# A change to a kernel

A Trainium2 kernel in raw Bass. Each change is traced through the code before it is run; then its result is given, and at the end why.

## The inputs

From the reference program:

~~~python
D_MODEL = 1024
BATCH = 1
SEQ = 512
DEPTH = 1
CHUNK = 64
N_META = 16
Q_BLOCK = 128
EPS = 1e-6
NEG_INF = -1e30
ROPE_BASE = 10000.0
FOX_HEADS = 8
FOX_HEAD_DIM = D_MODEL // (2 * FOX_HEADS)
FOX_WIDTH = FOX_HEADS * FOX_HEAD_DIM
MLA_HEADS = 8
MLA_NOPE_DIM = 64
MLA_ROPE_DIM = 32
MLA_V_DIM = D_MODEL // (2 * MLA_HEADS)
MLA_Q_RANK = D_MODEL // 4
MLA_KV_RANK = D_MODEL // 8
MLA_QK_DIM = MLA_NOPE_DIM + MLA_ROPE_DIM
MLA_WIDTH = MLA_HEADS * MLA_V_DIM
D_MIX = FOX_WIDTH + MLA_WIDTH
IN_SPLITS = (FOX_WIDTH, FOX_WIDTH, FOX_WIDTH, FOX_HEADS, FOX_WIDTH,
             MLA_Q_RANK, MLA_KV_RANK, MLA_ROPE_DIM, MLA_WIDTH)
D_IN = sum(IN_SPLITS)
CTX_LEN = 256
GRID_W = 64
D_MIX_2 = D_MODEL
HEAD_DIM = 64
ATT_HEADS = 8
ATT_KV_HEADS = 2
GQA_GROUP = ATT_HEADS // ATT_KV_HEADS
D_ATT = ATT_HEADS * HEAD_DIM
D_ATT_KV = ATT_KV_HEADS * HEAD_DIM
ATT_SCALE = HEAD_DIM ** -0.5
ROPE_THETA = 10000.0
ROPE_PAIRS = HEAD_DIM // 4
RWKV_HEADS = 8
RWKV_HEAD = 64
D_DECAY_LORA = 64
def setup_inputs(seed=0):
    out = dict(first_inputs(seed))
    for name, value in second_inputs(seed + 1).items():
        if name != "x":
            out[name + "_2"] = value
    return out
def setup_inputs(seed=0):
    import zlib
    import numpy as np
    out = dict(_drawn_inputs(seed))
    spreads = {}
    factors = {'q_norm': 4.3,
     'kv_norm': 2.828,
     'ctx_2': 4.161,
     'c_ctx_2': 3.316,
     'b_ada_2': 7.604,
     'q_gain_2': 8.0,
     'k_gain_2': 8.0,
     'decay_up_2': 8.0,
     'iclr_a0_2': 5.594,
     'iclr_up_2': 3.306,
     'k_k_2': 3.521,
     'k_a_2': 3.224,
     'lnx_g_2': 8.0,
     'lnx_b_2': 54.134,
     'ln1_b_2': 2.947,
     'ln2_b_2': 2.918}
    for name, (base, spread) in spreads.items():
        noise = np.random.default_rng([zlib.crc32(name.encode()), seed]).standard_normal(out[name].shape)
        drawn = base * np.exp(spread * noise) if base else spread * noise
        out[name] = __import__('jax').numpy.asarray(drawn.astype(out[name].dtype))
    for name, factor in factors.items():
        out[name] = (out[name] * factor).astype(out[name].dtype)
    return out
~~~

## The kernel

This version passes the check below. Parts that the changes do not touch are left out, as marked.

~~~python
from contextlib import ExitStack
import concourse.bass as bass
from concourse import mybir
F32 = mybir.dt.float32
ALU = mybir.AluOpType
ACT = mybir.ActivationFunctionType
AX = mybir.AxisListType.X
P = 128
D = 1024
KT = D // P
SEQ, META, CTX = 512, 16, 256
QT = SEQ // P
# ... lines 13 to 18 left out
RING = 4
SLOT = KT * 512
BANK = 512
# ... lines 22 to 24 left out
DECAY = 0.6065306597126334
NEG = -1e30
CONST = {}
# ... lines 28 to 35 left out
VEC = {}
# ... lines 37 to 39 left out
    VEC[_name] = (_at, _w)
# ... lines 41 to 79 left out
MAXF = (229344 - 16512) // 4 - RING * SLOT - 64
def place():
    placed, at = [], {}
# ... lines 83 to 85 left out
    for name, size, a, b in sorted(LIVES, key=order):
        off = MAXF - size if name == "xring" else 0
        for o, s in sorted((o, s) for o, s, pa, pb in placed if not (b < pa or pb < a)):
            if off + size <= o:
                break
            off = max(off, o + s)
        placed.append((off, size, a, b))
        at[name] = (off, size)
# ... lines 94 to 130 left out
def unit_list(w):
# ... lines 132 to 136 left out
    part = {"fq": (0, 512), "fk": (512, 512), "fv": (1024, 512), "fgate": (1544, 512), "cqkv": (2056, 416),
# ... lines 138 to 165 left out
def program(nc, w, out):
    at, top = place()
    with ExitStack() as ctx:
        arena = ctx.enter_context(nc.sbuf_tensor("arena", [P, top], F32))
        ring = ctx.enter_context(nc.sbuf_tensor("ring", [P, RING, SLOT], F32))
        PS = ctx.enter_context(nc.psum_tensor("PS", [P, 8 * BANK], F32))
        x1_dram = nc.dram_tensor("x1_scratch", (P, 4 * D), F32, kind="Internal").ap()
        sems = {}
        def sem(name):
            if name not in sems:
                sems[name] = ctx.enter_context(nc.semaphore(name))
            return sems[name]
# ... lines 178 to 181 left out
        def T(name, lo=0, n=None, p=(0, P)):
            off, size = at[name]
            assert lo + (size - lo if n is None else n) <= size, name
            return arena[p[0]:p[1], off + lo:off + (size if n is None else lo + n)]
        def C(name, lo=0, n=None, p=(0, P)):
            off, size = CONST[name]
            return T("const", off + lo, size - lo if n is None else n, p)
# ... lines 189 to 191 left out
        def small(n):
            small_at[0] += n
            assert small_at[0] <= 512
            return T("small", small_at[0] - n, n)
        def bank(b, lo=0, n=BANK, p=(0, P)):
            return PS[p[0]:p[1], b * BANK + lo:b * BANK + lo + n]
        def bc(ap, n):
            return ap.unsqueeze(2).broadcast_to([ap.shape[0], ap.shape[1], n])
        def rep(ap, n):
            return ap.unsqueeze(1).broadcast_to([ap.shape[0], n, ap.shape[1]])
        def unit(i):
# ... lines 203 to 206 left out
            where = ring[:, slot, :] if slot < RING else T("xring", (slot - RING) * SLOT, SLOT)
            return where.rearrange("p (k n) -> p k n", k=k)
        units = unit_list(w)
        U_UP, U_OUT, U_IN2, U_OUT2, U_EXP = 19, 21, 23, 29, 31
        st_sum, st_nmean, st_ss, st_var, st_std, st_rstd, st_nb = (small(6) for _ in range(7))
        mx, nbias, rsum, rinv = (small(32) for _ in range(4))
# ... lines 213 to 218 stand in the diff
        m8 = small(8)
        block = ctx.enter_context(nc.Block())
        phase_n = {}
# ... lines 222 to 242 left out
        def last_read(i):
            if i < U_UP:
                name, j = PROJ1_UNITS[i]
                last = (name, j) if name == "ada" else (name, max(a[2] for a in JOBS if a[1] == name))
                return sem("job_done"), [n for n, a in enumerate(JOBS) if a[1:3] == last][0] + 1
# ... lines 248 to 254 left out
            return sem("job_done"), [n for n, j in enumerate(JOBS) if j[1:3] == LAST_OF_UNIT[i]][0] + 1
        @block.sync
        def _(sp):
            sp.dma_start(T("const"), w["consts"]).then_inc(sem("const_loaded"), 16)
            sp.dma_start(T("vec"), w["vecs"]).then_inc(sem("vec_loaded"), 16)
# ... lines 260 to 276 left out
        def stats_act(act, link, tag, srcs, mean, junk):
            for i, (src, n) in enumerate(srcs):
                if mean:
                    act.wait_ge(sem("nmean_ready"), NMEANS[tag] + i + 1)
                link(act.activation(T(junk, 0, D, (0, n)), src, ACT.Square,
                                    bias=st_nmean[0:n, i:i + 1] if mean else 0.0,
# ... lines 283 to 375 left out
        def att_act(act, kind, base, scale):
            for i in range(32 + 2):
                if i < 32:
# ... lines 379 to 383 left out
                    act.activation(prob[:, g % 2, 0:n], PS[:, (g % 2) * 1024:(g % 2) * 1024 + n], ACT.Exp,
                                   bias=nbias[:, i:i + 1], scale=scale, accum_out=rsum[:, i:i + 1])\
                        .then_inc(sem("probs_ready"), 1)
                if i >= 2:
# ... lines 388 to 395 left out
                    act.activation(d, s, ACT.Copy).then_inc(sem("probT_act"), 1)
# ... lines 397 to 500 left out
        def jobs_pe(pe, phase, before=None):
# ... lines 502 to 520 left out
        vT = T("vT").rearrange("p (j t) -> p j t", t=TOK2)
        wal, gl = T("wal"), T("gl")
        def job_empty(e, is_act, name, i, s):
# ... lines 524 to 530 left out
            if name == "fk":
                for q in range(2):
                    half = (q * 64, q * 64 + 64)
# ... lines 534 to 536 left out
            if name == "ada":
                if i >= 2:
                    e.wait_ge(sem("job_done"), 1 + [n for n, j in enumerate(JOBS) if j[1:3] == ("adac", i - 2)][0])
                return copy(T("adarow", i % 2 * 512, 512), bank(A))
            if name == "adac" and i in PERM:
                half, c = (i % 2 * 64, i % 2 * 64 + 64), i // 2 * 8
# ... lines 543 to 575 left out
        def jobs_empty(e, which, phase, after=None):
# ... lines 577 to 609 left out
        hotT = T("hotT").rearrange("p (b t) -> p b t", b=2)
        xinT = T("xinT").rearrange("p (b k c) -> p b k c", b=2, k=KT)
        kkT = T("kkT").rearrange("p (j t) -> p j t", t=TOK2)
# ... lines 613 to 635 stand in the diff
            return T("scan", j * TOK2, TOK2)
        def rep2(ap, n):
            return ap.unsqueeze(1).broadcast_to([ap.shape[0], n, ap.shape[1], ap.shape[2]])
# ... lines 639 to 650 left out
        def rk_prod(j):
            return T("scan", (4 + j) * 512, 512)
        def kk_sq_all(n):
# ... lines 654 to 693 stand in the diff
            for b, t0, n in ((0, 0, 512), (1, 512, 256)):
                for j in range(4):
                    mm = pe.matmul(bank(b, 0, n, (0, 8)), C("headsum", j * 8, 8), kk_sq(j)[:, t0:t0 + n],
# ... lines 697 to 699 left out
            for j in range(4):
                if j >= 2:
                    pe.wait_ge(sem("kk_ready"), j - 1)
                for b, t0, n in ((0, 0, 512), (1, 512, 256)):
                    mm = pe.matmul(bank(4 + b if j % 2 else b, 0, n), C("headspread", j * P, P, (0, 8)),
# ... lines 705 to 769 stand in the diff
                    pe.wait_ge(sem("rw_out"), j - 1)
                A = 3 * (j % 2)
                pe.wait_ge(sem("rk_prod"), j + 1)
                pe.matmul(bank(A + 1), C("blockones"), rk_prod(j), start=True, stop=True)
                pe.matmul(bank(A + 2), T("gateup", j * P, P), gl[:, 0:512], start=True, stop=True)
                pe.wait_ge(*after("yn_ready"))
                for c in range(8):
                    for q in range(2):
                        mm = pe.matmul(bank(A, c * 64, 64, (q * 64, q * 64 + 64)),
                                       yacc[q * 64:q * 64 + 64, j, c, :], C("ident2", 0, 64, (q * 64, q * 64 + 64)),
                                       start=True, stop=True)
                mm.then_inc(sem("rw_cols"), 1)
        def experts_pe(pe):
            def gather(p):
                pe.wait_ge(sem("hot_ready"), p + 1)
                for half in range(2):
                    if p >= 1:
                        pe.wait_ge(sem("xin_dve" if half else "xin_act"), p)
# ... lines 788 to 856 left out
            for e in range(EXP + 1):
# ... lines 858 to 877 left out
                    gate_up(e, 1, u, 1)
                    u += 2
                if e >= 2 and e % 2 == 0:
# ... lines 881 to 900 stand in the diff
                dve.wait_ge(sem("p_ready"), g + 1)
# ... lines 902 to 909 stand in the diff
                                                   in0=kkT[:, :, tok:tok + 64], scalar=-1.0,
                                                   in1=by("Ee", d), op0=ALU.mult, op1=ALU.mult)
                if g >= 4:
                    for d in range(2):
                        tok = step_tok(g, d) - CTX
                        ins = dve.tensor_tensor(alrt[g % 2][:, 1, 4 * d:4 * d + 4, :], rT[:, :, tok:tok + 64],
                                                by("Ei", d), ALU.mult)
                ins.then_inc(sem("rt_ready"), 1)
# ... lines 918 to 920 left out
            add_offsets(0)
            for j in range(4):
                dve.wait_ge(sem("kk_spread"), j + 1)
# ... lines 924 to 976 stand in the diff
                    .then_inc(sem("rk_prod"), 1)
            y3 = T("yacc").rearrange("p (s n) -> p s n", n=64)
            link(dve.tensor_reduce(yst, y3, AX, ALU.add))
            link(dve.tensor_scalar(yst, yst, -1.0 / 64, None, ALU.mult))
            link(dve.tensor_tensor(y3, y3, bc(yst, 64), ALU.add))
# ... lines 982 to 987 left out
            dve.tensor_tensor(y3, y3, bc(yst, 64), ALU.mult).then_inc(stage("yn_ready"), 1)
# ... lines 989 to 991 left out
                link(dve.tensor_tensor(W["U"], vT[:, j, CTX:TOK2], bank(A + 1), ALU.mult))
                dve.wait_ge(sem("yn_affine"), j + 1)
                link(dve.tensor_tensor(rwT[:, j, :], rwT[:, j, :], W["U"], ALU.add))
                dve.tensor_tensor(rwT[:, j, :], rwT[:, j, :], bank(A + 2), ALU.mult).then_inc(sem("rw_out"), 1)
        @block.tensor
        def _(pe):
# ... lines 998 to 1090 left out
            for n in range(2):
                unit_wait(pe, U_OUT2 + n)
                for t in range(4):
                    for k in range(KT):
                        lhs = mixT2[:, k, t * P:t * P + P] if k < 4 else rwT[:, k - 4, t * P:t * P + P]
# ... lines 1096 to 1130 left out
        def _(act):
# ... lines 1132 to 1154 left out
            act.activation(lz, lz, ACT.Ln, bias=1.0).then_inc(stage("logf_ready"), 1)
# ... lines 1156 to 1175 left out
            for k in range(1, 8, 2):
                act.wait_ge(sem("mix_turned"), k + 1)
                act.activation(mixT[:, k, :], bank(k), ACT.Copy).then_inc(sem("mixT_act"), 1)
# ... lines 1179 to 1195 left out
            act.activation(wal[0:64, :], wal[0:64, :], ACT.Tanh).then_inc(sem("wal_ready"), 1)
            act.activation(gl[:, 0:512], gl[:, 0:512], ACT.Sigmoid).then_inc(sem("wal_ready"), 1)
            for t in range(6):
                act.wait_ge(sem("qk_turned"), t + 1)
                b = t % 2
                ins = act.activation(T("gkT", t * P, P), bank(b, 0, P), ACT.Copy)
                if t >= 2:
                    for gg in range(2):
                        lo = gg * 64
                        ins = act.activation(gqT[lo:lo + 64, 4 * gg:4 * gg + 4, (t - 2) * P:(t - 1) * P],
                                             bank(2 + b, 0, 512, (lo, lo + 64)).rearrange("p (j t) -> p j t", j=4),
                                             ACT.Copy)
                ins.then_inc(sem("qkT_ready"), 1)
            phase_end(act)
            att_act(act, "gqa", 64, GQA_SCALE)
# ... lines 1211 to 1243 stand in the diff
                act.wait_ge(sem("rw_cols"), j + 1)
                act.activation(rwT[:, j, :], bank(3 * (j % 2)), ACT.Identity, scale=T("vec", VEC["lnx_g"][0] + j, 1),
                               bias=T("vec", VEC["lnx_b"][0] + j, 1)).then_inc(sem("yn_affine"), 1)
            phase_end(act)
            act.dma_start(T("x2"), x1_dram).then_inc(sem("x1_back"), 16)
            act.dma_start(T("ln1"), w["ln1"].broadcast_to([P, 2 * D])).then_inc(sem("ln1_loaded"), 16)
            act.wait_ge(*after("mix2_turned"))
            act.activation(T("mixT2"), PS[:, 0:2048], ACT.Copy).then_inc(stage("mixT2_ready"), 1)
            act.wait_ge(*after("gt1_rep"))
            act.activation(T("grow"), PS[:, 0:1024], ACT.Copy).then_inc(stage("gt1_ready"), 1)
# ... lines 1254 to 1259 left out
            act.activation(T("grow2"), PS[:, 4 * BANK:6 * BANK], ACT.Copy).then_inc(stage("gt2_ready"), 1)
            act.wait_ge(*after("logits_in"))
            act.activation(T("aff"), T("aff"), ACT.Exp).then_inc(stage("aff_exp"), 1)
            phase_end(act)
            def xin_half(p):
                act.wait_ge(sem("gathered"), 2 * p + 1)
                for k in range(4):
                    ins = act.activation(xinT[:, p % 2, k, :], bank(4, k * P, P), ACT.Identity,
                                         scale=omsc[:, 16 + k:17 + k], bias=mod[:, 24 + k, 0:1])
                ins.then_inc(sem("xin_act"), 1)
            def hot_left(p):
# ... lines 1271 to 1273 left out
                act.activation(hotT[:, p % 2, :], bank(4), ACT.Copy).then_inc(sem("hotT_ready"), 1)
# ... lines 1275 to 1294 left out
            act.dma_start(T("ln2"), w["ln2"].broadcast_to([P, 2 * D])).then_inc(sem("ln2_loaded"), 16)
# ... lines 1296 to 1301 left out
        def _(dve):
            link = chain(dve, "dve_chain")
            dve.memset(T("small"), 1.0).then_inc(stage("small_clear"), 1)
# ... lines 1305 to 1322 left out
            dve.tensor_scalar(z, z, T("vec", VEC["b_f"][0], 1, (0, 8)), None, ALU.add).then_inc(stage("flog_ready"), 1)
# ... lines 1324 to 1389 left out
            def rope_q(name, i):
                dve.wait_ge(sem("slot_dve"), emptied([n for n, j in enumerate(JOBS) if j[1:3] == (name, i)][0])[1])
# ... lines 1392 to 1432 left out
            dve.wait_ge(sem("slot_act"), emptied([n for n, j in enumerate(JOBS) if j[1:3] == ("gkv", 5)][0])[1])
# ... lines 1434 to 1533 left out
            dve.tensor_tensor(aff, lg, bc(rmx, EXP), ALU.subtract).then_inc(stage("logits_in"), 1)
# ... lines 1535 to 1537 left out
            dve.tensor_tensor(aff, aff, bc(rri, EXP), ALU.mult).then_inc(stage("aff_ready"), 1)
# ... lines 1539 to 1583 left out
            def scatter_add(p):
                for t in range(4):
                    for n in range(2):
# ... lines 1587 to 1590 left out
                        to = x2[:, t, n * 512:n * 512 + 512]
                        dve.tensor_tensor(to, to, bank(6 + i % 2), ALU.add).then_inc(sem("added"), 1)
# ... lines 1593 to 1618 left out
        def _(pool):
# ... lines 1620 to 1635 left out
            pool.dma_start(T("norm_post"), w["norm_post"].broadcast_to([P, D])).then_inc(sem("npost_loaded"), 16)
# ... lines 1637 to 1642 left out
            pool.dma_start(T("gains"), w["gains"].broadcast_to([P, 128])).then_inc(sem("gains_loaded"), 16)
# ... lines 1644 to 1655 left out
            phase_end(pool)
            pool.dma_start(lora[0:64], w["decay_up_2"][0].rearrange("d k n -> k d n")).then_inc(sem("lora_loaded"), 16)
            pool.dma_start(lora[64:128], w["iclr_up_2"][0].rearrange("d k n -> k d n")).then_inc(sem("lora_loaded"), 16)
# ... lines 1659 to 1690 stand in the diff
            pool.memset(T("yacc"), 0.0)
# ... lines 1692 to 1702 stand in the diff
            pool.wait_ge(sem("gate_loaded"), 16)
            phase_end(pool)
            phase_end(pool)
# ... lines 1706 to 1730 left out
        lo, o = slice(d * 64, d * 64 + 64), n64
        before = (s < o) if d == 0 else (s > o)
# ... lines 1733 to 1735 left out
        for lv in range(6):
# ... lines 1737 to 1760 left out
        lo, n = VEC[name]
# ... lines 1762 to 1796 left out
~~~

## The check

Each version is built for the chip and then run in the instruction-level simulator with its race detector on. The run must end, and the outputs must be finite and agree with the reference within bounds. A version can fail by a data race, a semaphore race, a deadlock, NaN or inf, wrong values, a read of memory that it has not written, or a refusal by the build. The simulator fills memory that was never written with NaN and refuses most reads of bytes that still belong to an earlier tile.

## Change 1, to the kernel above

~~~diff
--- before.py
+++ after.py
@@ -213,6 +213,7 @@
         gss, gstd, grs = small(44), small(44), small(44)
         mss, mstd, mrs = small(10), small(10), small(10)
         omsc = small(32)
+        kah, kao = small(4), small(4)
         wcs = (small(8), small(8))
         yst, yvar, ystd = small(32), small(32), small(32)
         rmx, rsm, rri = small(4), small(4), small(4)
@@ -613,23 +614,33 @@
         yacc = T("yacc").rearrange("p (j c n) -> p j c n", j=4, n=64)
         lora = T("lora").rearrange("p (d n) -> p d n", d=2)
         SCAN = ("sg", "a", "P", "Ei", "Ev", "Ee", "kd", "alrt0", None, "alrt1", None, "bt", "S", "vN", "R1", "U",
-                "AT", "X", "XT", "Z", "AakT", "ArbT", "ArkT", "bkN", None)
+                "AbT", None, "X", "XT", "Z", "AakT", "ArkT", "bkN", None)
         assert len(SCAN) == N_SCAN
         W = {n: T("scan", i * 512, 512) for i, n in enumerate(SCAN) if n}
         alrt = [T("scan", SCAN.index(f"alrt{b}") * 512, 1024).rearrange("p (a s n) -> p a s n", a=2, n=64)
                 for b in range(2)]
-        bkN = T("scan", SCAN.index("bkN") * 512, 1024).rearrange("p (d a j n) -> p d a j n", d=2, a=2, n=64)
+        bkN = T("scan", SCAN.index("bkN") * 512, 1024).rearrange("p (a d m) -> p d a m", d=2, a=2)
         kkn = T("scan", SCAN.index("AakT") * 512, 2 * TOK2).rearrange("p (b t) -> p b t", b=2)
-        def hcol(d, h):
-            return d * 4 * BANK + h * 256
-        def hb(d, h):
-            return PS[:, hcol(d, h):hcol(d, h) + 256].rearrange("p (j n) -> p j n", n=64)
-        def wide(d, b):
-            return bank(4 * d + b).rearrange("p (j n) -> p j n", n=128)
+        AbT = T("scan", SCAN.index("AbT") * 512, 1024).rearrange("p (s n) -> p s n", n=128)
+        def pcol(b, d, half=0):
+            return (2 * b + d) * BANK + half * 256
+        def pair(b, half=0):
+            return PS[:, 2 * b * BANK:(2 * b + 2) * BANK].rearrange("p (d n) -> p d n", d=2)[:, :, half * 256:
+                                                                                            half * 256 + 256]
+        def pair4(b, half=0):
+            return PS[:, 2 * b * BANK:(2 * b + 2) * BANK].rearrange("p (d s n) -> p d s n", d=2, n=64)[
+                :, :, half * 4:half * 4 + 4, :]
+        def pair_wide(b, part):
+            return PS[:, 2 * b * BANK:(2 * b + 2) * BANK].rearrange("p (d s n) -> p d s n", d=2, n=128)[
+                :, :, :, part * 64:part * 64 + 64]
+        def both(name):
+            return W[name].rearrange("p (d m) -> p d m", d=2)
+        def both4(name):
+            return W[name].rearrange("p (d j n) -> p d j n", d=2, n=64)
+        def masks(name, i=0):
+            return C(name, i * 128, 128).rearrange("p (d n) -> p d n", d=2).unsqueeze(2).broadcast_to([P, 2, 4, 64])
         def by(name, d):
             return W[name][:, d * 256:d * 256 + 256].rearrange("p (j n) -> p j n", n=64)
-        def mask(name, d, i=0):
-            return rep(C(name, i * 128 + d * 64, 64), 4)
         def step_tok(g, d):
             return 64 * (g if d == 0 else (3 - g if g < 4 else 15 - g))
         def kk_sq(j):
@@ -654,40 +665,49 @@
             return T("scan", 0, n)
         def rwkv_pe(pe):
             pe.wait_ge(sem("lora_loaded"), 32)
-            def head(x, d, j, q):
-                return x[q * 64:q * 64 + 64, d * 256 + j * 64:d * 256 + j * 64 + 64]
-            def product(h, d, *pairs):
+            HOME, AWAY = 0, 1
+            def side(d, q, where):
+                return q if where == HOME or d == 0 else 1 - q
+            def op(x):
+                return lambda d, j, i: x[i * 64:i * 64 + 64, d * 256 + j * 64:d * 256 + j * 64 + 64]
+            def al_of(g):
+                return lambda d, j, i: alrt[g % 2][i * 64:i * 64 + 64, 0, 4 * d + j, :]
+            def rt_of(g):
+                return lambda d, j, i: alrt[g % 2][i * 64:i * 64 + 64, 1, 4 * d + j, :]
+            def ab_part(a):
+                return lambda d, j, i: AbT[i * 64:i * 64 + 64, 4 * d + j, a * 64:a * 64 + 64]
+            def eye(d, j, i):
+                return C("ident2", 0, 64, (i * 64, i * 64 + 64))
+            def product(b, half, to, *terms, clear="each"):
                 for j in range(4):
-                    lo = hcol(d, h) + j * 64
-                    for n, (lhs, rhs) in enumerate(pairs):
+                    for n, (lhs, rhs, at) in enumerate(terms):
                         for q in range(2):
-                            mm = pe.matmul(PS[q * 64:q * 64 + 64, lo:lo + 64], head(lhs, d, j, q), head(rhs, d, j, q),
-                                           start=(n == 0), stop=(n == len(pairs) - 1))
+                            for d in range(2):
+                                i, o = side(d, q, at), side(d, q, to)
+                                lo = pcol(b, d, half) + j * 64
+                                mm = pe.matmul(PS[o * 64:o * 64 + 64, lo:lo + 64], lhs(d, j, i), rhs(d, j, i),
+                                               start=(n == 0 and (clear == "each" or clear == "bank" and j == 0)),
+                                               stop=(n == len(terms) - 1), skip_group_check=(clear != "each"))
                 return mm
-            def turned(h, d, lhs):
-                for j in range(4):
-                    lo = hcol(d, h) + j * 64
-                    for q in range(2):
-                        mm = pe.matmul(PS[q * 64:q * 64 + 64, lo:lo + 64], lhs(j, q),
-                                       C("ident2", 0, 64, (q * 64, q * 64 + 64)), start=True, stop=True)
-                return mm
-            def two_products(b, d, lhs, g):
+            def two_products(b, lhs, g):
                 n = 2 if g >= 4 else 1
                 for j in range(4):
-                    lo = (4 * d + b) * BANK + j * 128
                     for q in range(2):
-                        mm = pe.matmul(PS[q * 64:q * 64 + 64, lo:lo + 64 * n], head(W[lhs], d, j, q),
-                                       alrt[g % 2][q * 64:q * 64 + 64, 0:n, 4 * d + j, :], start=True, stop=True)
+                        for d in range(2):
+                            o = side(d, q, AWAY)
+                            lo = (2 * b + d) * BANK + j * 128
+                            mm = pe.matmul(PS[o * 64:o * 64 + 64, lo:lo + 64 * n], op(W[lhs])(d, j, q),
+                                           alrt[g % 2][q * 64:q * 64 + 64, 0:n, 4 * d + j, :], start=True, stop=True)
                 return mm
             def lora_products(g):
                 for d in range(2):
                     tok = step_tok(g, d)
                     for j in range(4):
-                        c0, c1 = hcol(0, 6 + d) + j * 64, hcol(1, 6 + d) + j * 64
-                        pe.matmul(PS[:, c0:c0 + 64], lora[0:64, d, j * P:j * P + P], wal[0:64, tok:tok + 64],
+                        c = (4 * d + j) * 64
+                        pe.matmul(bank(6, c, 64), lora[0:64, d, j * P:j * P + P], wal[0:64, tok:tok + 64],
                                   start=True, stop=True)
-                        mm = pe.matmul(PS[:, c1:c1 + 64], lora[64:128, d, j * P:j * P + P],
-                                       wal[64:128, tok:tok + 64], start=True, stop=True)
+                        mm = pe.matmul(bank(7, c, 64), lora[64:128, d, j * P:j * P + P], wal[64:128, tok:tok + 64],
+                                       start=True, stop=True)
                 mm.then_inc(sem("lora_done"), 1)
             lora_products(0)
             pe.wait_ge(sem("kksq_ready"), 4)
@@ -705,65 +725,73 @@
                                    kkn[0:8, 1, t0:t0 + n], start=True, stop=True)
                 mm.then_inc(sem("kk_spread"), 1)
             pe.wait_ge(sem("kk_ready"), 4)
+            bN_op = op(T("scan", SCAN.index("bkN") * 512, 512))
+            kN_op = op(T("scan", SCAN.index("bkN") * 512 + 512, 512))
             for g in range(12):
                 lat = g >= 4
-                al = alrt[g % 2][:, 0].rearrange("p s n -> p (s n)")
-                rt = alrt[g % 2][:, 1].rearrange("p s n -> p (s n)")
                 pe.wait_ge(sem("rt_ready"), g + 1)
                 pe.wait_ge(sem("eb_ready"), g + 1)
-                for d in range(2):
-                    two_products(0, d, "bt", g).then_inc(sem("ab_done"), 1)
-                    product(4, d, (al, W["bt"]))
-                    tok = step_tok(g, d)
-                    turned(5, d, lambda j, q: vT[q * 64:q * 64 + 64, j, tok:tok + 64]).then_inc(sem("an_done"), 1)
-                    two_products(1, d, "kd", g).then_inc(sem("ak_done"), 1)
+                two_products(0, "bt", g).then_inc(sem("ab_done"), 1)
+                product(2, 0, AWAY, (al_of(g), op(W["bt"]), HOME))
+                product(2, 1, AWAY, (lambda d, j, i: vT[i * 64:i * 64 + 64, j, step_tok(g, d):step_tok(g, d) + 64], eye,
+                                     HOME)).then_inc(sem("an_done"), 1)
                 pe.wait_ge(sem("z_in"), g + 1)
-                for d in range(2):
-                    if g:
-                        pe.wait_ge(sem("s_ready"), 2 * g + d - 1)
-                    turned(6, d, lambda j, q: head(W["bt"], d, j, q))
-                    turned(7, d, lambda j, q: head(W["kd"], d, j, q)).then_inc(sem("rows_done"), 1)
-                for d in range(2):
-                    pe.wait_ge(sem("rows_ready"), 2 * g + d + 1)
-                    pe.wait_ge(sem("ak_ready"), 2 * g + d + 1)
-                    product(6, d, (al, W["S"]), (W["AakT"], W["vN"])).then_inc(sem("r1_done"), 1)
+                if g > 4:
+                    pe.wait_ge(sem("y_added"), 2 * (g - 4))
+                product(3, 0, AWAY, (op(W["bt"]), eye, HOME))
+                product(3, 1, AWAY, (op(W["kd"]), eye, HOME)).then_inc(sem("rows_done"), 1)
+                if g:
+                    pe.wait_ge(sem("s_summed"), g)
+                two_products(1, "kd", g).then_inc(sem("ak_done"), 1)
+                pe.wait_ge(sem("x0_ready"), g + 1)
+                pe.wait_ge(sem("vn_ready"), g + 1)
+                product(2, 0, HOME, (op(W["X"]), eye, AWAY), clear="bank").then_inc(sem("xt_done"), 1)
+                pe.wait_ge(sem("at_ready"), g + 1)
                 for lv in range(1, 6):
-                    for d in range(2):
-                        if lv == 1:
-                            pe.wait_ge(sem("x_started"), 2 * g + d + 1)
+                    if lv > 1:
+                        pe.wait_ge(sem("x_ready"), 4 * g + lv - 1)
+                    product(0, 0, HOME, (ab_part(0), op(W["X"]), AWAY)).then_inc(sem("z_done"), 1)
+                    if lv == 1:
+                        if g < 11:
+                            pe.wait_ge(sem("rows_ready"), 2 * g + 2)
+                            lora_products(g + 1)
+                        pe.wait_ge(sem("ak_ready"), g + 1)
+                        pe.wait_ge(sem("xt_ready"), 6 * g + 1)
+                        product(1, 0, AWAY, (op(W["XT"]), eye, HOME), clear="bank")
+                    if lv == 2:
+                        if g < 11:
+                            pe.wait_ge(sem("z_in"), g + 2)
                         else:
-                            pe.wait_ge(sem("x_ready"), 8 * g + 2 * lv + d - 3)
-                        product(0, d, (W["AT"], W["X"])).then_inc(sem("z_done"), 1)
-                    if lv == 1:
-                        pe.wait_ge(sem("r1_ready"), 2 * g + 2)
-                        if g < 11:
-                            lora_products(g + 1)
-                    for d in range(2):
-                        pe.wait_ge(sem("z_ready"), 10 * g + 2 * lv + d - 1)
-                        if lv > 1:
-                            pe.wait_ge(sem("xt_ready"), 10 * g + 2 * lv + d - 3)
-                        if lv < 5:
-                            product(2, d, (W["XT"], W["Z"]))
-                        product(4, d, (W["Z"], W["XT"])).then_inc(sem("dx_done"), 1)
-                if g < 11:
-                    pe.wait_ge(sem("z_in"), g + 2)
-                for d in range(2):
-                    pe.wait_ge(sem("xt_ready"), 10 * g + 9 + d)
-                    product(6, d, (W["XT"], W["R1"])).then_inc(sem("u_done"), 1)
-                for d in range(2):
-                    pe.wait_ge(sem("u_ready"), 2 * g + d + 1)
-                    bN = bkN[:, :, 0].rearrange("p d j n -> p d (j n)")
-                    kN = bkN[:, :, 1].rearrange("p d j n -> p d (j n)")
-                    if lat:
-                        product(7, d, (rt, W["S"]), (W["ArkT"], W["vN"]), (W["ArbT"], W["U"]))
-                    for j in range(4):
-                        lo = hcol(d, 6) + j * 64
-                        for n, (lhs, rhs) in enumerate(((kN, W["vN"]), (bN, W["U"]))):
-                            for q in range(2):
-                                mm = pe.matmul(PS[q * 64:q * 64 + 64, lo:lo + 64],
-                                               lhs[q * 64:q * 64 + 64, d, j * 64:j * 64 + 64], head(rhs, d, j, q),
-                                               start=(n == 0), stop=(n == 1))
-                    mm.then_inc(sem("ds_done"), 1)
+                            pe.wait_ge(sem("rows_ready"), 2 * g + 2)
+                        product(3, 0, HOME, (op(W["AakT"]), op(W["vN"]), AWAY), clear="bank")\
+                            .then_inc(sem("r1_begun"), 1)
+                    if lv == 3:
+                        pe.wait_ge(sem("r1_begun"), g + 1)
+                        if g:
+                            pe.wait_ge(sem("s_ready"), g)
+                        product(3, 0, HOME, (al_of(g), op(W["S"]), HOME), clear="no").then_inc(sem("r1_done"), 1)
+                    if lv == 5:
+                        product(1, 1, HOME, (kN_op, op(W["vN"]), AWAY), clear="bank")
+                        if lat:
+                            pe.wait_ge(sem("r1_ready"), g + 1)
+                            product(3, 1, HOME, (rt_of(g), op(W["S"]), HOME), clear="bank")
+                    pe.wait_ge(sem("z_ready"), 5 * g + lv)
+                    pe.wait_ge(sem("xt_ready"), 6 * g + lv)
+                    if lv < 5:
+                        product(1, 0, AWAY, (op(W["XT"]), op(W["Z"]), HOME), clear="no")\
+                            .then_inc(sem("x_done"), 1)
+                    product(2, 0, HOME, (op(W["Z"]), op(W["XT"]), HOME), clear="no")\
+                        .then_inc(sem("xt_done"), 1)
+                pe.wait_ge(sem("xt_ready"), 6 * g + 6)
+                pe.wait_ge(sem("r1_ready"), g + 1)
+                product(0, 1, AWAY, (op(W["XT"]), op(W["R1"]), HOME)).then_inc(sem("u_done"), 1)
+                if lat:
+                    product(3, 1, HOME, (op(W["ArkT"]), op(W["vN"]), AWAY), clear="no")
+                    pe.wait_ge(sem("arb_ready"), g - 3)
+                pe.wait_ge(sem("u_ready"), g + 1)
+                product(1, 1, HOME, (bN_op, op(W["U"]), AWAY), clear="no").then_inc(sem("ds_done"), 1)
+                if lat:
+                    product(3, 1, HOME, (ab_part(1), op(W["U"]), AWAY), clear="no").then_inc(sem("y_done_scan"), 1)
             pe.wait_ge(sem("gate_loaded"), 16)
             for j in range(4):
                 if j >= 2:
@@ -881,20 +909,25 @@
                     scatter(e // 2 - 1)
         def rwkv_dve(dve, link):
             kk_k = VEC["k_k"][0]
+            ka = T("vec", VEC["k_a"][0], 4)
+            dve.tensor_scalar(kah, ka, 0.5, None, ALU.mult)
+            dve.tensor_scalar(kao, ka, -0.5, 1.0, ALU.mult, ALU.add).then_inc(sem("ka_ready"), 1)
             for j in range(4):
                 link(dve.tensor_scalar(kkT[:, j, :], kT[:, j, :], T("vec", kk_k + j, 1), None, ALU.mult))
                 dve.tensor_tensor(kk_sq(j), kkT[:, j, :], kkT[:, j, :], ALU.mult).then_inc(sem("kksq_ready"), 1)
             def add_offsets(g):
                 dve.wait_ge(sem("lora_done"), g + 1)
-                for d in range(2):
-                    dve.tensor_tensor(by("sg", d), hb(0, 6 + d), bc(T("vec", VEC["w0"][0] + 4 * d, 4), 64), ALU.add)
-                    ins = dve.tensor_tensor(by("a", d), hb(1, 6 + d), bc(T("vec", VEC["a0"][0] + 4 * d, 4), 64), ALU.add)
+                for name, b, off in (("a", 7, "a0"), ("sg", 6, "w0")):
+                    ins = dve.tensor_tensor(W[name].rearrange("p (s n) -> p s n", n=64),
+                                            bank(b).rearrange("p (s n) -> p s n", n=64), bc(T("vec", VEC[off][0], 8), 64),
+                                            ALU.add)
                 ins.then_inc(sem("z_in"), 1)
             def running_sums(g):
-                dve.wait_ge(sem("tanh_done"), g + 1)
+                dve.wait_ge(sem("sg_tanh"), g + 1)
                 dve.tensor_scalar(W["sg"], W["sg"], 0.5, 0.5, ALU.mult, ALU.add).then_inc(sem("sg_ready"), 1)
                 dve.wait_ge(sem("sg_ready"), g + 1)
                 dve.tensor_tensor_scan(W["P"][:, 0:256], C("seg", 0, 256), W["sg"][:, 0:256], 0.0, ALU.mult, ALU.add)
+            def other_sums(g):
                 dve.tensor_tensor_scan(W["P"][:, 256:512][:, ::-1], C("seg", 256, 256)[:, ::-1],
                                        W["sg"][:, 256:512][:, ::-1], 0.0, ALU.mult, ALU.add)\
                     .then_inc(sem("p_ready"), 1)
@@ -902,8 +935,6 @@
                 dve.tensor_tensor(W["Ee"], W["P"], W["sg"], ALU.subtract).then_inc(sem("ex_ready"), 1)
             def decayed(g):
                 dve.wait_ge(sem("e_ready"), g + 1)
-                if g >= 2:
-                    dve.wait_ge(sem("ds_done"), 2 * (g - 1))
                 for d in range(2):
                     tok = step_tok(g, d)
                     ins = dve.scalar_tensor_tensor(out=alrt[g % 2][:, 0, 4 * d:4 * d + 4, :],
@@ -924,53 +955,49 @@
                 A = 4 * (j % 2) * BANK
                 dve.tensor_tensor(kkT[:, j, :], kkT[:, j, :], PS[:, A:A + 768], ALU.mult).then_inc(sem("kk_ready"), 1)
             running_sums(0)
+            other_sums(0)
             decayed(0)
             dve.wait_ge(sem("state_clear"), 1)
             for g in range(12):
                 lat = g >= 4
-                for d in range(2):
-                    dve.wait_ge(sem("at_ready"), 2 * g + d + 1)
-                    dve.tensor_tensor(by("XT", d), wide(d, 0)[:, :, 0:64], mask("level", d), ALU.mult)
-                    if lat:
-                        dve.tensor_tensor(by("ArbT", d), wide(d, 0)[:, :, 64:128], mask("incl", d), ALU.mult)
-                    dve.wait_ge(sem("an_done"), 2 * g + d + 1)
-                    dve.tensor_tensor(by("X", d), hb(d, 4), mask("pair0", d), ALU.mult).then_inc(sem("x0_ready"), 1)
-                    dve.wait_ge(sem("ak_done"), 2 * g + d + 1)
-                    ins = dve.tensor_tensor(by("AakT", d), wide(d, 1)[:, :, 0:64], mask("strict", d), ALU.mult)
-                    if lat:
-                        ins = dve.tensor_tensor(by("ArkT", d), wide(d, 1)[:, :, 64:128], mask("incl", d), ALU.mult)
-                    ins.then_inc(sem("ak_ready"), 1)
+                dve.wait_ge(sem("an_done"), g + 1)
+                dve.tensor_tensor(both4("X"), pair4(2), masks("pair0"), ALU.mult).then_inc(sem("x0_masked"), 1)
+                dve.wait_ge(sem("x0_masked"), g + 1)
+                x = W["X"].rearrange("p (s n) -> p s n", n=64)
+                dve.tensor_tensor(x, x, rep(C("ident2"), 8), ALU.add).then_inc(sem("x0_ready"), 1)
+                dve.wait_ge(sem("ak_done"), g + 1)
+                ins = dve.tensor_tensor(both4("AakT"), pair_wide(1, 0), masks("strict"), ALU.mult)
+                if lat:
+                    ins = dve.tensor_tensor(both4("ArkT"), pair_wide(1, 1), masks("incl"), ALU.mult)
+                ins.then_inc(sem("ak_ready"), 1)
                 for lv in range(1, 6):
+                    dve.wait_ge(sem("z_done"), 5 * g + lv)
+                    dve.tensor_tensor(both4("Z"), pair4(0), masks("levelT", lv), ALU.mult).then_inc(sem("z_ready"), 1)
+                    if g < 11:
+                        if lv == 1:
+                            add_offsets(g + 1)
+                        if lv == 2:
+                            running_sums(g + 1)
+                        if lv == 3:
+                            other_sums(g + 1)
+                        if lv == 5:
+                            decayed(g + 1)
+                dve.wait_ge(sem("ds_done"), g + 1)
+                dve.tensor_tensor(both("S"), both("S"), pair(1, 1), ALU.add).then_inc(sem("s_summed"), 1)
+                dve.wait_ge(sem("s_summed"), g + 1)
+                dve.wait_ge(sem("wc_ready"), g + 1)
+                st = W["S"].rearrange("p (s n) -> p s n", n=64)
+                dve.tensor_tensor(st, st, bc(wcs[g % 2], 64), ALU.mult).then_inc(sem("s_ready"), 1)
+                if lat:
+                    dve.wait_ge(sem("y_done_scan"), g - 3)
                     for d in range(2):
-                        dve.wait_ge(sem("z_done"), 10 * g + 2 * lv + d - 1)
-                        dve.tensor_tensor(by("Z", d), hb(d, 0), mask("levelT", d, lv), ALU.mult)\
-                            .then_inc(sem("z_ready"), 1)
-                    if g < 11 and lv == 1:
-                        add_offsets(g + 1)
-                    if g < 11 and lv == 2:
-                        running_sums(g + 1)
-                    if g < 11 and lv == 3:
-                        decayed(g + 1)
-                    for d in range(2):
-                        dve.wait_ge(sem("dx_done"), 10 * g + 2 * lv + d - 1)
-                        if lv < 5:
-                            dve.tensor_tensor(by("X", d), by("X", d), hb(d, 2), ALU.add)\
-                                .then_inc(sem("x_ready"), 1)
-                        dve.tensor_tensor(by("XT", d), by("XT", d), hb(d, 4), ALU.add)\
-                            .then_inc(sem("xt_ready"), 1)
-                for d in range(2):
-                    dve.wait_ge(sem("ds_done"), 2 * g + d + 1)
-                    dve.tensor_tensor(by("S", d), by("S", d), hb(d, 6), ALU.add).then_inc(sem("s_summed"), 1)
-                    if lat:
                         if g > 4 or d:
                             dve.wait_ge(sem("y_added"), 2 * (g - 4) + d)
                         y = yacc[:, :, (step_tok(g, d) - CTX) // 64, :]
-                        dve.tensor_tensor(y, y, hb(d, 7), ALU.add).then_inc(sem("y_added"), 1)
-                    dve.wait_ge(sem("s_summed"), 2 * g + d + 1)
-                    dve.wait_ge(sem("wc_ready"), g + 1)
-                    dve.tensor_tensor(by("S", d), by("S", d), bc(wcs[g % 2][:, 4 * d:4 * d + 4], 64),
-                                      ALU.mult).then_inc(sem("s_ready"), 1)
-            dve.wait_ge(sem("s_ready"), 24)
+                        dve.tensor_tensor(y, y, PS[:, pcol(3, d, 1):pcol(3, d, 1) + 256]
+                                          .rearrange("p (j n) -> p j n", n=64), ALU.add).then_inc(sem("y_added"), 1)
+            dve.wait_ge(sem("s_ready"), 12)
+            dve.wait_ge(sem("y_added"), 16)
             for j in range(4):
                 dve.scalar_tensor_tensor(out=rk_prod(j), in0=rT[:, j, :], scalar=T("vec", VEC["r_k"][0] + j, 1),
                                          in1=kT[:, j, CTX:TOK2], op0=ALU.mult, op1=ALU.mult)\
@@ -1211,33 +1238,63 @@
             phase_end(act)
             act.wait_ge(*after("kksum_done"))
             act.activation(kkn[0:8, 0, :], PS[0:8, 0:768], ACT.Sqrt).then_inc(stage("kkroot"), 1)
-            def exponentials(g):
+            def rates(g):
                 act.wait_ge(sem("z_in"), g + 1)
-                act.activation(W["a"], W["a"], ACT.Tanh, scale=0.5)
-                act.activation(W["sg"], W["sg"], ACT.Tanh, scale=0.5).then_inc(sem("tanh_done"), 1)
+                if g:
+                    act.wait_ge(sem("wc_ready"), g)
+                act.activation(W["sg"], W["sg"], ACT.Tanh, scale=0.5).then_inc(sem("sg_tanh"), 1)
+                act.activation(W["a"], W["a"], ACT.Tanh, scale=0.5).then_inc(sem("a_tanh"), 1)
+            def key_factors(g):
+                act.wait_ge(sem("a_tanh"), g + 1)
+                for j in range(4):
+                    ins = act.activation(both4("kd")[:, :, j, :], both4("a")[:, :, j, :], ACT.Identity,
+                                         scale=kah[:, j:j + 1], bias=kao[:, j:j + 1])
+                ins.then_inc(sem("kf_ready"), 1)
+            def decays(g):
                 act.wait_ge(sem("p_ready"), g + 1)
-                act.activation(W["Ei"], W["P"], ACT.Exp, scale=-DECAY)
-                act.activation(W["Ev"], W["P"], ACT.Exp, scale=DECAY)
+                act.activation(W["Ev"], W["P"], ACT.Exp, scale=DECAY).then_inc(sem("ev_ready"), 1)
+                act.activation(W["Ei"], W["P"], ACT.Exp, scale=-DECAY).then_inc(sem("ei_ready"), 1)
+            def decays_before(g):
                 act.wait_ge(sem("ex_ready"), g + 1)
                 act.activation(W["Ee"], W["Ee"], ACT.Exp, scale=-DECAY).then_inc(sem("e_ready"), 1)
-            exponentials(0)
+            act.wait_ge(sem("ka_ready"), 1)
+            rates(0)
+            key_factors(0)
+            decays(0)
+            decays_before(0)
             for g in range(12):
+                n = 128 if g >= 4 else 64
+                act.wait_ge(sem("ab_done"), g + 1)
+                act.activation(AbT[:, :, 0:n], PS[:, 0:2 * BANK].rearrange("p (s n) -> p s n", n=128)[:, :, 0:n],
+                               ACT.Copy).then_inc(sem("at_ready"), 1)
+                act.wait_ge(sem("x0_masked"), g + 1)
+                act.activation(both("vN"), pair(2, 1), ACT.Copy).then_inc(sem("vn_ready"), 1)
+                act.wait_ge(sem("rows_done"), g + 1)
                 for d in range(2):
-                    act.wait_ge(sem("ab_done"), 2 * g + d + 1)
-                    act.activation(by("AT", d), wide(d, 0)[:, :, 0:64], ACT.Copy).then_inc(sem("at_ready"), 1)
-                for d in range(2):
-                    act.wait_ge(sem("rows_done"), 2 * g + d + 1)
-                    act.activation(bkN[:, d], bank(4 * d + 3).rearrange("p (a j n) -> p a j n", a=2, n=64), ACT.Copy)
-                    act.wait_ge(sem("x0_ready"), 2 * g + d + 1)
-                    act.activation(by("vN", d), hb(d, 5), ACT.Copy).then_inc(sem("rows_ready"), 1)
-                for d in range(2):
-                    act.wait_ge(sem("r1_done"), 2 * g + d + 1)
-                    act.activation(by("R1", d), hb(d, 6), ACT.Copy).then_inc(sem("r1_ready"), 1)
-                if g < 11:
-                    exponentials(g + 1)
-                for d in range(2):
-                    act.wait_ge(sem("u_done"), 2 * g + d + 1)
-                    act.activation(by("U", d), hb(d, 6), ACT.Copy).then_inc(sem("u_ready"), 1)
+                    act.activation(bkN[:, d], bank(6 + d).rearrange("p (a m) -> p a m", a=2), ACT.Copy)\
+                        .then_inc(sem("rows_ready"), 1)
+                    if d == 0:
+                        act.wait_ge(sem("xt_done"), 6 * g + 1)
+                        act.activation(both("XT"), pair(2, 0), ACT.Copy).then_inc(sem("xt_ready"), 1)
+                for lv in range(1, 6):
+                    if lv < 5:
+                        act.wait_ge(sem("x_done"), 4 * g + lv)
+                        act.activation(both("X"), pair(1, 0), ACT.Copy).then_inc(sem("x_ready"), 1)
+                    act.wait_ge(sem("xt_done"), 6 * g + lv + 1)
+                    act.activation(both("XT"), pair(2, 0), ACT.Copy).then_inc(sem("xt_ready"), 1)
+                    if lv == 1 and g < 11:
+                        rates(g + 1)
+                    if lv == 2 and g < 11:
+                        key_factors(g + 1)
+                    if lv == 3:
+                        act.wait_ge(sem("r1_done"), g + 1)
+                        act.activation(both("R1"), pair(3, 0), ACT.Copy).then_inc(sem("r1_ready"), 1)
+                        if g < 11:
+                            decays(g + 1)
+                    if lv == 4 and g < 11:
+                        decays_before(g + 1)
+                act.wait_ge(sem("u_done"), g + 1)
+                act.activation(both("U"), pair(0, 1), ACT.Copy).then_inc(sem("u_ready"), 1)
             act.wait_ge(*after("yvar_ready"))
             act.activation(ystd, yvar, ACT.Sqrt).then_inc(stage("ystd_ready"), 1)
             for j in range(4):
@@ -1659,32 +1716,25 @@
             pool.dma_start(T("gateup"), w["gate_up_2"][0]).then_inc(sem("gate_loaded"), 16)
             ka = T("vec", VEC["k_a"][0], 4)
             def factors(g):
-                pool.wait_ge(sem("tanh_done"), g + 1)
-                pool.tensor_scalar(W["a"], W["a"], 0.5, 0.5, ALU.mult, ALU.add).then_inc(sem("pool_chain"), 1)
-                pool.wait_ge(sem("pool_chain"), 4 * g + 1)
-                if g:
-                    pool.wait_ge(sem("rows_done"), 2 * g)
+                pool.wait_ge(sem("a_tanh"), g + 1)
+                pool.tensor_scalar(W["bt"], W["a"], 0.5, 0.5, ALU.mult, ALU.add).then_inc(sem("pool_chain"), 1)
+                pool.wait_ge(sem("pool_chain"), 3 * g + 1)
                 if g == 0:
                     pool.wait_ge(sem("kk_ready"), 4)
                 for d in range(2):
                     tok = step_tok(g, d)
-                    pool.tensor_tensor(by("bt", d), kkT[:, :, tok:tok + 64], by("a", d), ALU.mult)
-                pool.tensor_scalar(W["kd"], W["a"], 1.0, None, ALU.subtract).then_inc(sem("pool_chain"), 1)
-                pool.wait_ge(sem("pool_chain"), 4 * g + 2)
-                for d in range(2):
-                    ins = pool.tensor_tensor(by("kd", d), by("kd", d), bc(ka, 64), ALU.mult)
+                    ins = pool.tensor_tensor(by("bt", d), by("bt", d), kkT[:, :, tok:tok + 64], ALU.mult)
                 ins.then_inc(sem("pool_chain"), 1)
-                pool.wait_ge(sem("pool_chain"), 4 * g + 3)
-                pool.tensor_scalar(W["kd"], W["kd"], 1.0, None, ALU.add).then_inc(sem("pool_chain"), 1)
-                pool.wait_ge(sem("pool_chain"), 4 * g + 4)
+                pool.wait_ge(sem("kf_ready"), g + 1)
                 for d in range(2):
                     tok = step_tok(g, d)
                     ins = pool.tensor_tensor(by("kd", d), by("kd", d), kT[:, :, tok:tok + 64], ALU.mult)
-                ins.then_inc(sem("kd_ready"), 1)
-                pool.wait_ge(sem("kd_ready"), g + 1)
-                pool.wait_ge(sem("e_ready"), g + 1)
+                ins.then_inc(sem("pool_chain"), 1)
+                pool.wait_ge(sem("ev_ready"), g + 1)
+                pool.wait_ge(sem("pool_chain"), 3 * g + 3)
                 pool.tensor_tensor(W["bt"], W["bt"], W["Ev"], ALU.mult)
                 pool.tensor_tensor(W["kd"], W["kd"], W["Ev"], ALU.mult).then_inc(sem("eb_ready"), 1)
+                pool.wait_ge(sem("ei_ready"), g + 1)
                 for d in range(2):
                     ins = pool.tensor_copy(wcs[g % 2][:, 4 * d:4 * d + 4], by("Ei", d)[:, :, 63 if d == 0 else 0])
                 ins.then_inc(sem("wc_ready"), 1)
@@ -1692,11 +1742,10 @@
             pool.memset(W["S"], 0.0).then_inc(sem("state_clear"), 1)
             factors(0)
             for g in range(12):
-                for d in range(2):
-                    pool.wait_ge(sem("x0_ready"), 2 * g + d + 1)
-                    pool.tensor_tensor(by("X", d), by("X", d), rep(C("ident2"), 4), ALU.add)
-                    pool.tensor_tensor(by("XT", d), by("XT", d), rep(C("ident2"), 4), ALU.add)\
-                        .then_inc(sem("x_started"), 1)
+                if g >= 4:
+                    pool.wait_ge(sem("at_ready"), g + 1)
+                    arb = AbT.rearrange("p (d j) n -> p d j n", d=2)[:, :, :, 64:128]
+                    pool.tensor_tensor(arb, arb, masks("incl"), ALU.mult).then_inc(sem("arb_ready"), 1)
                 if g < 11:
                     factors(g + 1)
             pool.wait_ge(sem("lora_loaded"), 32)
~~~

### Trace

1. The hunks in order.
 - Small tiles: `kah, kao = small(4), small(4)` adds 8 columns.
 - Scan map: `AT`→`AbT` (two slots), `ArbT` goes, the `None` after `bkN` stays; new views `pair`, `pair4`, `pair_wide`, `both`, `masks`.
 - PE: products cover both d; AWAY swaps the partition half for d=1; accumulation carries on across products with `clear="bank"`/`"no"`.
 - PE main loop: new waits, one increment per step for both d.
 - DVE: `ka_ready`, add_offsets, sums, the mask loop, S and y updates.
 - ACT: rates, key_factors, decays, copies of X, XT, R1, U.
 - Pool: factors on `bt`, `arb` mask.

2. Scan size. Old list: sg,a,P,Ei,Ev,Ee,kd (7), alrt0,None,alrt1,None (11), bt,S,vN,R1,U (16), AT,X,XT,Z (20), AakT,ArbT,ArkT,bkN,None (25). New: through U 16, AbT,None,X,XT,Z (21), AakT,ArkT,bkN,None (25). The assert holds. `kkn` starts at AakT (slot 21, previously 20) and is 2*768=1536 columns = 3 slots: 21, 22, 23 (AakT, ArkT, bkN). It fits. `kk_spread` completes before the loop writes these, by `kk_ready` 4.

3. PSUM map: `pair(b)` is banks 2b, 2b+1, one per d. lora uses banks 6 (sg) and 7 (a). pair 3 is also banks 6 and 7, so rows, lora, R1 and y share them.
 Trip g=0: lora(0) → add_offsets(0) → `z_in`=1. PE rows wait `z_in`≥1, then bank 6/7 are written. ACT copies both d after `rows_done`; `rows_ready` reaches 2. At lv 1, lora(1) waits `rows_ready`≥2. At lv 2 r1 waits `z_in`≥2. R1 is copied by ACT after `r1_done`. Next trip's rows wait `z_in` (already met at g+1) and, for g>4, `y_added`≥2(g-4). Are R1 reads finished before rows of g+1? PE waited `r1_ready`≥g+1 before u. Yes. At g=5: `y_added`≥2, both y reads of g=4. Closed.

4. Open groups, bank × quadrant. `product(2,0,…, clear="bank")` sets start only at j=0, n=0, for q 0 and 1 and each d, at halves o. Each start clears the bits of bank×quadrants of half o, once per half. Later j overwrite where bits are clear. But for HOME with AWAY terms, o=q and i differs: both halves covered. Good. Half 1 of pair 2 (vN) is read by ACT before? Clearing bits does not alter data; PE waited `vn_ready` anyway.
 Pair 2 half 0: X masks read it by DVE; `x0_ready` waited. XT then accumulates with ZᵀXT each level; no other start in banks 4, 5 until next trip's product(2,0). Good.
 Pair 1: `two_products(1,"kd")` writes banks 2, 3; `ak_ready` waited; then X identity at lv 1 with bank start, x accumulations, clear no. At lv 5 `product(1,1,kN, clear="bank")` clears bits of half 0 too; X's last accumulation was lv 4, whose matmuls are issued earlier. ACT's read of lv 4's X: is `x_ready` waited? At lv=5 PE waits `x_ready`≥4g+4. Yes.
 Pair 1 half 1: kN then bN "no"; no start between. The next trip's `two_products(1)` waits `s_summed`≥g. Closed.

5. Pair 3: r1 begun with bank start in half 0, then al·S "no". Is there a start in between? lv 2 to lv 3 has none in banks 6/7. Then at lv 5 `product(3,1, rt·S, clear="bank")` after `r1_ready`. Then ArkT and ab_part "no". Each j's accumulation order suits. Half 1 at lv 2: R1's bank start clears; half 1 restarted later. When lat, lv 5's start clears; columns overwritten at j=0 with start and for j>0 with bits clear. Within one product, q and d order: start for j=0 in both halves precedes j=1. Good. Half 0's bits also are cleared and unused.

6. Pair 0: `two_products(0)` fills banks 0, 1; ACT copies AbT, `at_ready`; PE waits it before z at half 0 (start each). Half 1: U product, start each. ACT reads half 1 after `u_done`; PE next writes pair 0 in the next trip: `two_products(0)`, after `u_ready`≥g+1. Bank collision: DVE reads Z half 0 at lv 5 with `z_ready` waited before u product. Next lv's z overwrites half 0: PE waited `z_ready`. Closed.

7. Bank conflict in pair 1/2/3 across engines. Pair 2: at loop start PE writes 2,0 and 2,1. DVE reads half 0 (X), ACT reads half 1 only after `x0_masked`. PE `xt` waits `vn_ready`. x0's next-trip write of pair 2 needs XT read by ACT: `xt_ready` 6g+6 waited. Levels: before writing xt at lv, `xt_ready`≥6g+lv waited, so the copy is done. Good. Pair 1, X copy at lv: next write at lv+1 follows `x_ready` at the loop top. Pair 3: y read by DVE; lora(g+1) at lv 1 follows rows, ordered by `y_added`; for g=11 the final: `rw_cols` etc. use banks A=0..5, after `yn_ready` or `rk_prod`. Banks 1, 2 are written after `rk_prod`, itself after `s_ready` 12 and `y_added` 16. ds bank 2/3 read done. Lora bank 6/7: DVE reads a (bank 7) and sg (bank 6) with only PE writing; R1 waits `z_in`.
 g=4's rows: `y_added` not waited, y not yet used. Right.

8. Mathematical halves. HOME: o=q; AWAY: d=1 result stored at the other half. bt as lhs from home q: i=q, output AWAY. So AbT, X, AakT and ArkT live AWAY. XT from X (i at AWAY, to HOME): lhs X, out home; good. z = AbT(AWAY)·X(AWAY) → HOME Z. x += XT(HOME)ᵀ Z(HOME) → AWAY. xt += Zᵀ XT HOME → HOME. R1 = AakT(AWAY)·vN(AWAY)→HOME, plus al·S at HOME. U = XT·R1 HOME→AWAY. S += kN(AWAY)ᵀ vN(AWAY) → HOME; y: ArkT AWAY, AbT AWAY, rt·S HOME → HOME. Consistent. The contraction side i and the output side o differ for d=1 in products from HOME to AWAY or AWAY to HOME, a legal row/column tile pairing.
 Row tiles: two TensorE writes from different row tiles of one tiling mode into one bank×quadrant at once raise a collision, by the Trainium skill's PSUM page. Is this met? In `al·S` (HOME) after `AakT·vN` (AWAY) for d=1, output half o=0 comes from row half i=1 then i=0. The q/d loop interleaves: within one product, for d=1, each (bank, half) has one row tile; d=0 and d=1 are different banks. Across products the row tile changes: r1 begun at lv 2 then al·S at lv 3, with `r1_begun` waited at g+1 on PE itself. That wait closes it. For lv 5: bank 3 (d=1): `product(1,1,kN AWAY→HOME)` follows x at lv 4 (XT HOME→AWAY): x writes o=1-q from i=q; kN writes o=q from i=1-q. Half 0 from row half 1 in both. Same tile. But bN later, same. Bank 7, d=1: rt·S (HOME→HOME: half 0 from row 0), then ArkT (AWAY→HOME: half 0 from row 1), separated by waits on `z_ready`, `u_done`'s chain and other products; `xt_ready` 6g+6 depends on lv-5 xt issued after rt·S, and PE matmuls complete in order. Closed. Then ab_part AWAY, same tile.
 Bank 5, d=1: X eye AWAY→HOME (half 0 from row 1), then Z·XT HOME→HOME; `xt_ready`≥6g+1 waits the copy. Closed. bank 5 at start: prior xt done. Product(2,0) and (2,1) both HOME→AWAY: same. Bank 1: z AWAY→HOME, then U HOME→AWAY: half 0 from row 1 both. two_products same. Bank 7: rows HOME→AWAY; lora(64-row tiles writing all 128 columns, rows 0 for bank 6, rows 64 for bank 7) after `rows_ready`. Then r1 after `z_in`. Closed.

9. SBUF hazards. `W["sg"]`, `W["a"]` of g+1: add_offsets(g+1) at lv 1 writes a; Pool and ACT readers of a(g): `kf`, `bt`. DVE's write is after `lora_done` g+2, after `rows_ready`, after `rt_ready`/`eb_ready` g+1: Pool's bt, kf consumed. sg(g) read by Ee subtract on DVE, same queue and long finished via `e_ready`.
 rates(g+1) waits `wc_ready` g+1. Ei(g+1) by ACT: decayed read Ei(g), `rt_ready` precedes; wc copy covered. Ev read: `eb_ready`. P(g+1): ACT read of P(g) ended before `e_ready`. Ee(g+1) write: decayed(g)'s read is covered by `rt_ready`, which PE waits for before the `z_done` that DVE waits for.
 kd(g+1) written by key_factors at ACT lv 2, after `xt_done` 6g+3: PE's kd uses (`two_products(1)`, rows) precede it. bt(g+1) by Pool after `a_tanh`, emitted at lv 1 after `xt_done` 6g+2: bt uses precede. Closed.
 alrt[(g+1)%2] written at lv 5 of g; g-1's readers: al/rt·S at g-1 are before `z_done` of g. The removed `ds_done` wait is thus covered.
 AakT(g+1) written after `ak_done`; r1 of g earlier. ArkT(g) read before ak_done. vN(g+1): ACT after `x0_masked`; readers kN·vN, ArkT·vN earlier on PE than `an_done`. bkN(g+1): `rows_done`, after bN U of g. AbT(g+1): after `ab_done`, but `ab_part(1)·U` of g precedes; Pool's arb(g): `arb_ready` waited by PE. Pool arb writes 64:128 while PE reads 0:64; disjoint.
 X(g+1) by DVE after `an_done`; X of g last read at z. XT next write ok. S: DVE writes after `ds_done`, but y's `rt·S` precedes ds on PE; `al·S` waits `s_ready`≥g. For g=0 S comes from `state_clear`; DVE waited it before x0, ordering PE transitively. yacc memset precedes `state_clear` on Pool; left as earlier, although it carries no increment of its own.

10. Deadlock question: PE at lv 2 waits `z_in` g+2, DVE after z lv 1: `lora_done` issued at PE lv 1. ACT lv 3 waits `r1_done`: PE emits at lv 3 before z_ready. ACT order lv 3: x_done, xt_done, r1_done fine. DVE lv 2 running_sums waits `sg_tanh` from ACT lv 1, needs `z_in`. ACT decays lv 3 waits `p_ready` from DVE lv 3, which needs `z_done` lv 3, available from x_ready lv 2. decayed at lv 5 waits `e_ready` at ACT lv 4, needing `ex_ready`. No cycle. PE `ak` at `s_summed` g fine. Pool chain: 3 per g expected (+1, +2, +3) and 3 increments; matches.

11. Same-engine order on DVE: add_offsets has no wait to sg. running_sums scan waits `sg_ready`; other_sums then p_ready; Ee subtract: an unprinted wait line sits between (934). ACT `Ee` waits it. S update chain waits. `ident2` rep 8 fine; DVE reads only one PSUM input. `both4("kd")[:,:,j,:]` ACT scale [P,1] legal. bt in-place Pool waits chain. kf on ACT then Pool waits. `kah`: small cleared, `small_clear` long before; ACT waits `ka_ready`, whose first op `kah` is earlier on DVE's FIFO without its own increment. The skill's FIFO queue states in-order. Size of small: total unseen, the assert at 512; sum printed: 42+128+132+30+32+16+96+12+8=496 plus 8 is 504, lines 214 to 217 wholly shown by the diff context.

12. w0/a0: `T("vec", VEC["w0"][0], 8)` equals old 4d offsets. `masks(name, lv)`: lv*128 with d halves, as before. The level-0 "level" mask is replaced by XT from X's transpose: equal if pair0 and level 0 are transposes, plausible. kd factor: a=0.5t+0.5, 1+(a-1)ka = 0.5ka·t + 1-0.5ka: matches.

13. The weighing points to a pass. The riskiest new access is the changed row tile on banks 6/7, closed by `pe.wait_ge(sem("r1_begun"), g + 1)`; the remaining doubt is open groups and unprinted lines.

Verdict before the run: it passes the check (chance of passing: 71 in 100).

### Result

The version passed the check. It also gave the right result on a Trainium2 chip.

## Why change 1 passed

A near version failed with a data race:

~~~text
RaceCondition: Single-core race (core 0)
READ(arena) without proper synchronization with prior op WRITE(arena) which is DVE instruction #921, but this READ is only synchronized with DVE instructions through #920.
Prior Instruction I-14791 : DVE TensorTensor wait:S[y_added]>=15 out=[dt.float32@arena_set+4128:[[36760, 128], [512, 4], [1, 64]]] in=[dt.float32@arena_set+4128:[[36760, 128], [512, 4], [1, 64]], dt.float32@PS_set+3840:[[4096, 128], [1, 256]]] op=AluOpType.add  update:S[y_added]++1
[cut]
~~~

From that version to this one:

~~~diff
--- before.py
+++ after.py
@@ -998,4 +998,5 @@
                                           .rearrange("p (j n) -> p j n", n=64), ALU.add).then_inc(sem("y_added"), 1)
             dve.wait_ge(sem("s_ready"), 12)
+            dve.wait_ge(sem("y_added"), 16)
             for j in range(4):
                 dve.scalar_tensor_tensor(out=rk_prod(j), in0=rT[:, j, :], scalar=T("vec", VEC["r_k"][0] + j, 1),
~~~

The weak place is the end of the scan on DVE. In the earlier code each `y_added` add came before the S multiply that increments `s_ready`, so `s_ready` at 24 trailed the last write to `yacc`. The new code issues that multiply first and both `y` adds after it, so `dve.wait_ge(sem("s_ready"), 12)` no longer covers them.

Twelve `s_ready` and sixteen `y_added` increments occur. The wait inside the loop reaches 15 at most, before the last add. `dve.wait_ge(sem("y_added"), 16)` covers that add before `tensor_reduce(yst, y3, AX, ALU.add)` reads `yacc`.

The near version lacks exactly that line. Its message names the write as the add waiting `y_added`>=15, with PSUM input at 3840 = 7*512+256, which is `pcol(3, 1, 1)`: the last add, d=1. Sync "through #920" fits the d=0 add covered by that wait. The reader is not named; likely it is the `tensor_reduce`, since `rk_prod` reads `rT` and `kT`.

The message decides for the checker. The Trainium skill's VectorE page says DRAIN does not make a same-engine read after write safe, but also that one intervening DVE op removed the measured staleness. Four `rk_prod` ops intervene here, so harm from the near version on the chip is open (not run).

The trace in hindsight. The forecast was right. Steps 3 to 9 carry it. Step 7 named "`y_added` 16", but only for PSUM banks; no step tested the final read of `yacc`, and step 13 named another access as riskiest.

Step 11 is false: "an unprinted wait line sits between"; `dve.wait_ge(sem("p_ready"), g + 1)` is printed.

Step 8 is false in one part: it counts "`u_done`'s chain" among the waits between `rt·S` and the `ArkT` product, but `pe.wait_ge(sem("u_ready"), g + 1)` stands after that product. The wait on `xt_ready` at `6 * g + 6`, which step 8 also names, is what separates them.

Step 10 is false in "3 per g expected (+1, +2, +3)": Pool waits only at `3 * g + 1` and `3 * g + 3`; three increments is right.

Step 12's "plausible" mask identity is a guess on unprinted constants; the passing values settle it for these inputs. The pass also settles, for the checker, step 11's `kah` without its own increment and step 9's `yacc` memset; the chip's right result adds no proof of order.

To carry over. When a change moves a write behind the increment that a later wait relied on, recheck that wait against the last write, even for a reader on the same VectorE queue.
